# A change to a kernel

A Trainium2 kernel in Tile. Each change is traced through the code before it is run; then its result is given, and at the end why.

## The inputs

From the reference program:

~~~python
D_MODEL = 1024
BATCH = 1
SEQ = 512
DEPTH = 2
N_MIXERS = 3
BLOCK = 128
ROPE_THETA = 500000.0
ROPE_FRAC = 4
EPS = 1e-6
NEG_INF = -1e30
A_HEADS = 8
A_QK_DIM = 128
A_ROPE_DIM = A_QK_DIM // ROPE_FRAC
A_NOPE_DIM = A_QK_DIM - A_ROPE_DIM
A_V_DIM = 128
A_KV_RANK = 256
IDX_HEADS = 16
IDX_DIM = 64
TOPK_MAX = 256
B_HEADS = 16
B_KV_HEADS = 4
B_HEAD_DIM = 64
B_WINDOW = 128
C_HEADS = 8
C_HEAD_DIM = 128
C_BRANCHES = ((128, 1), (512, 4), (2048, 16))
MEM_LEN = 256
MEM_HEADS = 4
MEM_HEAD_DIM = 64
MEM_WIDTH = MEM_HEADS * MEM_HEAD_DIM
D_FF = 2816
CONV_WIDTH = 3
MIX_WIDTH = 1024
OUT_IN = MIX_WIDTH + MEM_WIDTH
A_SPLITS = (A_HEADS * A_QK_DIM, A_KV_RANK, A_ROPE_DIM, IDX_HEADS * IDX_DIM, IDX_DIM, IDX_HEADS, MEM_WIDTH)
B_SPLITS = (B_HEADS * B_HEAD_DIM, B_KV_HEADS * B_HEAD_DIM, B_KV_HEADS * B_HEAD_DIM, MEM_WIDTH)
C_SPLITS = (C_HEADS * C_HEAD_DIM, C_HEADS * C_HEAD_DIM, C_HEADS * C_HEAD_DIM, MEM_WIDTH)
N_A = len(range(0, DEPTH, N_MIXERS))
EXPAND = 2
def setup_inputs(seed=0):
    out = dict(first_inputs(seed))
    for name, value in second_inputs(seed + 1).items():
        if name != "x":
            out[name + "_2"] = value
    return out
def setup_inputs(seed=0):
    import zlib
    import numpy as np
    out = dict(_drawn_inputs(seed))
    spreads = {}
    factors = {'g_mem': 8.0,
     'a_kv_norm': 6.797,
     'b_sinks': 5.94,
     'f_conv_b': 2.875,
     'a_norm_2': 5.295,
     'kv_norm_2': 64.0,
     'cmp_pos_k_2': 58.858,
     'cmp_pos_v_2': 30.176,
     'b_norm_2': 64.0,
     'final_norm_2': 29.799,
     'g_ffn': 3.87}
    for name, (base, spread) in spreads.items():
        noise = np.random.default_rng([zlib.crc32(name.encode()), seed]).standard_normal(out[name].shape)
        drawn = base * np.exp(spread * noise) if base else spread * noise
        out[name] = __import__('jax').numpy.asarray(drawn.astype(out[name].dtype))
    for name, factor in factors.items():
        out[name] = (out[name] * factor).astype(out[name].dtype)
    return out
~~~

## The kernel

This version passes the check below. Parts that the changes do not touch are left out, as marked.

~~~python
from contextlib import ExitStack, contextmanager
import numpy as np
import concourse.bass as bass
import concourse.tile as tile
from concourse import mybir
from concourse._compat import with_exitstack
F32 = mybir.dt.float32
FR = mybir.dt.float32r
I32 = mybir.dt.int32
AF = mybir.ActivationFunctionType
ALU = mybir.AluOpType
AX = mybir.AxisListType
PSUM = bass.MemoryType.PSUM
S = 512
D = 1024
EPS = 1e-6
NEG = -1e30
FILL = -1e37
TAKEN = -3e38
THETA = 500000.0
SWAP8 = list(range(8, 16)) + list(range(0, 8)) + list(range(16, 32))
SWAP16 = list(range(16, 32)) + list(range(0, 16))
_COLS = {}
_n = 0
for _name, _w in (
    ("g_mix0", 8), ("g_mix1", 8), ("g_ffn0", 8), ("g_ffn1", 8), ("g_mem", 8), ("g_final", 8),
    ("a_norm", 8), ("kv_norm", 8), ("b_norm", 8), ("final_norm", 8), ("a_kv_norm", 2),
    ("fcw0", 66), ("fcw1", 66), ("fcb0", 22), ("fcb1", 22), ("scw", 48), ("sinks", 16),
    ("pos_k", 16), ("pos_v", 16), ("inv", 1), ("sgn", 1),
):
    _COLS[_name] = (_n, _w)
    _n += _w
NPAR = _n
ROW_OFF = [0, 128, 384, 768]
PT_OFF = [0, 512, 1024, 896]
WAIT = object()
LOADED = object()
class Queue:
    def __init__(self, kern):
        self.kern = kern
        self.tasks = []
    def add(self, gen, name=None):
        self.tasks.append([gen, name, 0])
    def advance(self, task):
        r = next(task[0])
        if r is LOADED:
            task[2] = 1
            return self.advance(task)
        task[2] += 1
        return r
    def ahead(self):
        if len(self.tasks) > 1 and self.tasks[0][2] > 3 and not self.tasks[1][2] and self.kern.wlive < 2:
            self.tasks[1][2] = 1
            r = next(self.tasks[1][0])
            assert r is LOADED or r is WAIT
    def step(self):
        for n, task in enumerate(self.tasks[:2]):
            try:
                if self.advance(task) is not WAIT:
                    self.ahead()
                    return True
            except StopIteration:
                self.tasks.pop(n)
                return True
        return False
    def fill(self, n):
        while n > 0 and self.tasks and self.step():
            n -= 1
    def until(self, name):
        n = 0
        while any(t[1] == name for t in self.tasks):
            n = 0 if self.step() else n + 1
            assert n < 100
    def drain(self):
        n = 0
        while self.tasks:
            n = 0 if self.step() else n + 1
            assert n < 100
def run(gen):
    for _ in gen:
        pass
def pipeline(heads, skew, queue, fill):
    n = len(heads)
    for i in range(-skew, n):
        if i + skew < n:
            heads[i + skew].scores()
        if i >= 0:
            heads[i].transpose()
        queue.fill(fill)
        if i >= 0:
            heads[i].values()
class Head:
    def __init__(self, scores, transpose, values):
        self.scores, self.transpose, self.values = scores, transpose, values
class Kern:
    def __init__(self, ctx, tc, d, out, npg=58):
        self.tc, self.nc, self.d, self.out = tc, tc.nc, d, out
        pool = lambda name, bufs, **kw: ctx.enter_context(tc.tile_pool(name=name, bufs=bufs, **kw))
        self.const = pool("const", 1)
        self.pgp = pool("pg", npg)
        self.wrp = pool("wr", 3)
        self.whp = pool("wh", 2)
        self.wlp = pool("wl", 2)
        self.smp = pool("sm", 24)
        self.ps_mm = pool("ps_mm", 2, space=PSUM)
        self.ps_s = pool("ps_s", 2, space=PSUM)
        self.ps_t = pool("ps_t", 2, space=PSUM)
        self.ps_o = pool("ps_o", 2, space=PSUM)
        self.wn = 0
        self.wlive = 0
        self.lo_dve = 0
        self.setup()
    @contextmanager
    def attention(self):
        with ExitStack() as es:
            for name, bufs in (("row", 3), ("pth", 2), ("ptl", 2), ("nsa", 1)):
                setattr(self, name + "p", es.enter_context(self.tc.tile_pool(name=name, bufs=bufs)))
            yield
    @contextmanager
    def more_pages(self, n):
        with self.tc.tile_pool(name="yp", bufs=n) as self.yp:
            self.yfree = n
            yield
    def ysplit(self, src):
        hl = []
        for _ in range(2):
            hl.append(self.yp.tile([128, S], FR, tag="y", name="y") if self.yfree else self.page(FR))
            self.yfree = max(0, self.yfree - 1)
        self.split(src, *hl)
        return hl
    def page(self, dt=F32):
        return self.pgp.tile([128, S], dt, tag="pg", name="pg")
    def sm(self, n, dt=F32):
        t = self.smp.tile([128, 16], dt, tag="sm", name="sm")
        return t[:, 0:n]
    def mmt(self):
        return self.ps_mm.tile([128, S], F32, tag="mm", name="mm")
    def st(self):
        return self.ps_s.tile([128, S], F32, tag="s", name="s")
    def tt(self):
        return self.ps_t.tile([128, S], F32, tag="t", name="t")
    def ot(self):
        return self.ps_o.tile([128, S], F32, tag="o", name="o")
    def col(self, name, i=0, n=1):
        c0, w = _COLS[name]
        return self.par[:, c0 + i:c0 + i + n]
    def split(self, src, hi, lo, he="A", le="V"):
        nc = self.nc
        if he == "A":
            nc.scalar.copy(out=hi, in_=src)
        else:
            nc.vector.tensor_copy(out=hi, in_=src)
        e = nc.vector if le == "V" else nc.gpsimd
        e.tensor_tensor(out=lo, in0=src, in1=hi.bitcast(F32), op=ALU.subtract)
    def mul(self, out, a, b, e="V"):
        (self.nc.vector if e == "V" else self.nc.gpsimd).tensor_tensor(out=out, in0=a, in1=b, op=ALU.mult)
    def add(self, out, a, b, e="V"):
        (self.nc.vector if e == "V" else self.nc.gpsimd).tensor_tensor(out=out, in0=a, in1=b, op=ALU.add)
    def mm(self, out, lhsT, rhs, start, stop):
        self.nc.tensor.matmul(out=out, lhsT=lhsT, rhs=rhs, start=start, stop=stop)
    def mm3(self, out, lh, ll, rh, rl, start, stop):
        self.mm(out, lh, rh, start, False)
        self.mm(out, lh, rl, False, False)
        self.mm(out, ll, rh, False, stop)
    def wload(self, dram, c0, cn):
        nc = self.nc
        raw = self.wrp.tile([128, 1024], F32, tag="wr", name="wr")
        nc.sync.dma_start(out=raw[:, 0:cn], in_=dram[:, c0:c0 + cn])
        hi = self.whp.tile([128, 1024], FR, tag="wh", name="wh")
        lo = self.wlp.tile([128, 1024], FR, tag="wl", name="wl")
        self.wn += 1
        dve = self.lo_dve and self.wn % self.lo_dve == 0
        self.split(raw[:, 0:cn], hi[:, 0:cn], lo[:, 0:cn], "A", "V" if dve else "P")
        return hi, lo
    def proj(self, *args, **kw):
        run(self.proj_g(*args, **kw))
    def proj_g(self, ps, dram, rhs, M=128, chunk=8, K=None):
        K = K or len(rhs)
        n = -(-K // chunk)
        per = -(-K // n)
        for c0 in range(0, K, per):
            cn = min(per, K - c0)
            wh, wl = self.wload(dram, c0 * M, cn * M)
            self.wlive += 1
            yield LOADED
            for k in range(cn):
                while c0 + k >= len(rhs):
                    yield WAIT
                rh, rl = rhs[c0 + k]
                sl = slice(k * M, (k + 1) * M)
                self.mm3(ps, wh[:, sl], wl[:, sl], rh, rl, c0 + k == 0, c0 + k == K - 1)
                if k == cn - 1:
                    self.wlive -= 1
                yield
    def setup(self):
        nc, const = self.nc, self.const
        self.par = const.tile([128, NPAR], F32, name="par")
        nc.sync.dma_start(out=self.par, in_=self.d["par"])
        self.ident = const.tile([128, 128], F32, name="ident")
        nc.gpsimd.memset(self.ident, 1.0)
        nc.gpsimd.affine_select(out=self.ident, in_=self.ident, pattern=[[1, 128]], compare_op=ALU.is_equal,
                                fill=0.0, base=0, channel_multiplier=-1)
        self.ones = const.tile([128, 128], F32, name="ones")
        nc.vector.memset(self.ones, 1.0)
        self.mhalf = const.tile([128, 4], F32, name="mhalf")
        nc.vector.memset(self.mhalf, -0.5)
        self.cmask = const.tile([128, S], F32, name="cmask")
        nc.gpsimd.memset(self.cmask, 0.0)
        nc.gpsimd.affine_select(out=self.cmask[:, 384:512], in_=self.cmask[:, 384:512], pattern=[[-1, 128]],
                                compare_op=ALU.is_ge, fill=NEG, base=0, channel_multiplier=1)
        self.bmask = const.tile([128, 256], F32, name="bmask")
        nc.gpsimd.memset(self.bmask, 0.0)
        nc.gpsimd.affine_select(out=self.bmask, in_=self.bmask, pattern=[[-1, 256]],
                                compare_op=ALU.is_ge, fill=NEG, base=128, channel_multiplier=1)
        nc.gpsimd.affine_select(out=self.bmask, in_=self.bmask, pattern=[[1, 256]],
                                compare_op=ALU.is_ge, fill=NEG, base=-1, channel_multiplier=-1)
        self.kmask = const.tile([128, 4, 32], F32, name="kmask")
        nc.gpsimd.memset(self.kmask, 0.0)
        nc.gpsimd.affine_select(out=self.kmask, in_=self.kmask, pattern=[[128, 4], [-16, 32]],
                                compare_op=ALU.is_ge, fill=NEG, base=-31, channel_multiplier=1)
    def rope_tables(self, posf):
        nc = self.nc
        twopi = 2.0 * np.pi
        c1 = 6.28125
        c2 = float(np.round((twopi - c1) * 2 ** 19) / 2 ** 19)
        c3 = float(np.float32(twopi - c1 - c2))
        magic = 12582912.0
        pi = float(np.nextafter(np.float32(np.pi), np.float32(0)))
        ang = self.page()
        nc.vector.tensor_scalar(out=ang, in0=posf, scalar1=self.col("inv"), scalar2=None, op0=ALU.mult)
        both = []
        for shift in (0.25, 0.0):
            k = self.page()
            nc.vector.tensor_scalar(out=k, in0=ang, scalar1=float(np.float32(1 / twopi)), scalar2=shift,
                                    op0=ALU.mult, op1=ALU.add)
            nc.vector.tensor_scalar(out=k, in0=k, scalar1=magic, scalar2=None, op0=ALU.add)
            nc.vector.tensor_scalar(out=k, in0=k, scalar1=-magic, scalar2=None, op0=ALU.add)
            r = self.page()
            for n, c in enumerate((c1, c2, c3)):
                nc.vector.scalar_tensor_tensor(out=r, in0=k, scalar=-c, in1=r if n else ang, op0=ALU.mult, op1=ALU.add)
            if shift:
                nc.vector.tensor_scalar(out=r, in0=r, scalar1=float(np.float32(np.pi / 2)), scalar2=None, op0=ALU.add)
            nc.vector.tensor_scalar(out=r, in0=r, scalar1=pi, scalar2=-pi, op0=ALU.min, op1=ALU.max)
            nc.scalar.activation(out=r, in_=r, func=AF.Sin)
            both.append(r)
        nc.vector.tensor_scalar(out=both[1], in0=both[1], scalar1=self.col("sgn"), scalar2=None, op0=ALU.mult)
        t16, t32 = [], []
        for n, src in enumerate(both):
            p = self.page()
            nc.scalar.copy(out=p[0:64], in_=src[0:64])
            nc.scalar.copy(out=p[64:128], in_=src[0:64])
            t16.append(p)
            p = self.page()
            nc.vector.memset(p[0:96], 1.0 - n)
            nc.scalar.copy(out=p[96:128], in_=src[96:128])
            t32.append(p)
        return t16, t32, both
    def sq_add(self, acc, src, g=None, last=False):
        nc = self.nc
        sq = self.page()
        kw = {} if g is None else {"scale": g}
        nc.scalar.activation(out=sq, in_=src, func=AF.Square, **kw)
        if acc is None:
            return sq
        self.add(acc, acc, sq, "V" if last else "P")
        return acc
    def ms_col(self, acc, nblk, scale, eps=EPS):
        nc = self.nc
        ps = self.st()
        accs = acc if isinstance(acc, list) else [acc]
        for i in range(nblk):
            for n, a in enumerate(accs):
                self.mm(ps[:, 2 * i:2 * i + 2], a[:, 128 * i:128 * i + 128], self.ones[:, 0:2], n == 0, n == len(accs) - 1)
        ms = self.sm(nblk)
        nc.vector.tensor_scalar(out=ms, in0=ps[:, 0:2 * nblk].rearrange("p (i two) -> p i two", two=2)[:, :, 0],
                                scalar1=scale, scalar2=eps, op0=ALU.mult, op1=ALU.add)
        return ms
    def rsqrt(self, ms):
        n = ms.shape[-1]
        rc = self.sm(n)
        self.nc.gpsimd.tensor_tensor(out=rc, in0=ms, in1=self.mhalf[:, 0:n], op=ALU.pow)
        return rc
    def bcast(self, rc):
        nc = self.nc
        n = rc.shape[-1]
        dg = self.page()
        dv = dg[:, 0:128 * n].rearrange("p (i t) -> p i t", i=n)
        self.mul(dv, self.ident[:, None, :].to_broadcast([128, n, 128]), rc.unsqueeze(2).to_broadcast([128, n, 128]))
        ps = self.st()
        self.mm(ps[:, 0:128 * n], self.ones, dg[:, 0:128 * n], True, True)
        rb = self.page()
        nc.scalar.copy(out=rb[:, 0:128 * n], in_=ps[:, 0:128 * n])
        return rb
    def stats(self, acc, nblk=4, scale=1.0 / D):
        rc = self.rsqrt(self.ms_col(acc, nblk, scale))
        return rc, self.bcast(rc)
    def stats_g(self, acc, n1, n2, nblk, scale, done):
        for _ in range(n1):
            yield WAIT
        rc = self.rsqrt(self.ms_col(acc, nblk, scale))
        for _ in range(n2):
            yield WAIT
        done(rc, self.bcast(rc))
    def gsplit(self, x, gname, k):
        nc = self.nc
        g = self.col(gname, k) if isinstance(gname, str) else gname[:, k:k + 1]
        hi, lo = self.page(FR), self.page(FR)
        nc.scalar.activation(out=hi, in_=x, func=AF.Copy, scale=g)
        nc.vector.scalar_tensor_tensor(out=lo, in0=x, scalar=g, in1=hi.bitcast(F32), op0=ALU.mult, op1=ALU.subtract)
        return hi, lo
    def scaled(self, cs, rb, e="V"):
        r = []
        for t in cs:
            p = self.page()
            self.mul(p, t, rb, e)
            r.append(p)
        return r
    def rope(self, ps, cs, masks=(SWAP8,)):
        nc = self.nc
        C, Sn = cs
        sh = self.page()
        n = 128 // len(masks)
        for i, m in enumerate(masks):
            nc.vector.stream_shuffle(out=sh[i * n:(i + 1) * n], in_=ps[i * n:(i + 1) * n], mask=m)
        q = self.page()
        self.mul(q, ps, C)
        self.mul(sh, sh, Sn)
        self.add(q, q, sh)
        return q
    def stack2(self, q, le="V"):
        nc = self.nc
        s0, s1 = self.page(FR), self.page(FR)
        e = nc.vector if le == "V" else nc.gpsimd
        nc.scalar.copy(out=s0[0:64], in_=q[0:64])
        nc.scalar.copy(out=s1[64:128], in_=q[64:128])
        e.tensor_tensor(out=s0[64:128], in0=q[0:64], in1=s0[0:64].bitcast(F32), op=ALU.subtract)
        e.tensor_tensor(out=s1[0:64], in0=q[64:128], in1=s1[64:128].bitcast(F32), op=ALU.subtract)
        return s0, s1
    def rep_split(self, k, r0, hi, lo):
        nc = self.nc
        src = k[r0:r0 + 64]
        o = 64 - r0
        nc.scalar.copy(out=hi[r0:r0 + 64], in_=src)
        nc.scalar.copy(out=hi[o:o + 64], in_=src)
        for b in (r0, o):
            nc.vector.tensor_tensor(out=lo[b:b + 64], in0=src, in1=hi[r0:r0 + 64].bitcast(F32), op=ALU.subtract)
    def score64(self, ps, qs, blk, kh, kl):
        t = slice(128 * blk, 128 * blk + 128)
        self.mm(ps, qs[:, t], kh, True, False)
        self.mm(ps, qs[:, t], kl, False, True)
    def normalise(self, row, r4, segs, e):
        nc = self.nc
        for i, (o, n) in enumerate(segs):
            r = r4[:, i:i + 1]
            if e == "P":
                self.mul(row[:, o:o + n], row[:, o:o + n], r.to_broadcast([128, n]), "P")
            else:
                nc.vector.tensor_scalar(out=row[:, o:o + n], in0=row[:, o:o + n], scalar1=r, scalar2=None, op0=ALU.mult)
    def transpose_rows(self, row, banks):
        nc = self.nc
        th = self.pthp.tile([128, 1280], FR, tag="pth", name="pth")
        tl = self.ptlp.tile([128, 1280], FR, tag="ptl", name="ptl")
        at = 0
        for blocks in banks:
            ps = self.tt()
            for b, o in enumerate(blocks):
                nc.tensor.transpose(out=ps[:, 128 * b:128 * b + 128], in_=row[:, o:o + 128], identity=self.ident)
            n = 128 * len(blocks)
            self.split(ps[:, 0:n], th[:, at:at + n], tl[:, at:at + n])
            at += n
        return th, tl
    CAUSAL_BANKS = [[ROW_OFF[i] for i in range(4)],
                    [ROW_OFF[i] + 128 for i in range(1, 4)] + [ROW_OFF[3] + 384],
                    [ROW_OFF[i] + 256 for i in range(2, 4)]]
    def causal_head(self, score, masks, scale, values, gate=None):
        nc = self.nc
        st = {}
        def scores():
            row = st["row"] = self.rowp.tile([128, 1280], F32, tag="row", name="row")
# ... lines 380 to 395 left out
            nc.vector.reciprocal(out=r4, in_=r4)
            if gate is not None:
                self.mul(r4, r4, gate)
            self.normalise(row, r4, [(ROW_OFF[i], 128 * (i + 1)) for i in range(4)], "P")
        def transpose():
            st["t"] = self.transpose_rows(st["row"], self.CAUSAL_BANKS)
        return Head(scores, transpose, lambda: values(*st["t"]))
    def pv64(self, o, blocks, start, stop):
        n = len(blocks)
        for b, (v, ph, pl, c, w) in enumerate(blocks):
            self.mm(o[:, c:c + w], v, ph, start and b == 0, False)
            self.mm(o[:, c:c + w], v, pl, False, stop and b == n - 1)
    def causal_blocks(self, vs, th, tl):
        return [(vs[j], th[:, PT_OFF[j]:PT_OFF[j] + 512 - 128 * j], tl[:, PT_OFF[j]:PT_OFF[j] + 512 - 128 * j],
                 128 * j, 512 - 128 * j) for j in range(4)]
    def o_add(self, dst, o):
        tmp = self.page()
        self.nc.scalar.copy(out=tmp[0:64], in_=o[64:128])
        self.add(dst, o[0:64], tmp[0:64])
    def fsplit(self, src, le="V"):
        hi, lo = self.page(FR), self.page(FR)
        self.split(src, hi, lo, "A", le)
        return hi, lo
    def mem_load(self):
        self.mem_raw = []
        for kk in range(4):
            p = self.page()
            self.nc.sync.dma_start(out=p.rearrange("p (a t) -> p a t", a=2),
                                   in_=self.d["memT"].rearrange("(k p) t -> p k t", p=128)[:, 2 * kk:2 * kk + 2, :])
            self.mem_raw.append(p)
    def mem_norm(self):
# ... lines 427 to 432 left out
        for kk in range(4):
            hi, lo = self.page(FR), self.page(FR)
            for a in range(2):
                sl = slice(256 * a, 256 * a + 256)
                g = self.col("g_mem", 2 * kk + a)
                nc.scalar.activation(out=hi[:, sl], in_=raw[kk][:, sl], func=AF.Copy, scale=g)
                nc.vector.scalar_tensor_tensor(out=lo[:, sl], in0=raw[kk][:, sl], scalar=g, in1=hi[:, sl].bitcast(F32),
                                               op0=ALU.mult, op1=ALU.subtract)
                hl.append((hi[:, sl], lo[:, sl]))
        self.mem_hl = hl
        def done(rc, rb):
            self.mem_rc, self.mem_rb = rc, rb
        yield from self.stats_g(acc, 4, 6, 2, 1.0 / D, done)
    def mem_kv(self, layer, done):
        nc = self.nc
        kh = [self.page(FR), self.page(FR)]
        kl = [self.page(FR), self.page(FR)]
        for t in range(2):
            ps = self.mmt()
            yield from self.proj_g(ps[:, 0:256], self.d["w_mem_k"][layer, t], self.mem_hl)
            km = self.page()
            self.mul(km[:, 0:256], ps[:, 0:256], self.mem_rb[:, 0:256])
            for a in range(2):
                sl = slice(256 * a, 256 * a + 256)
                self.rep_split(km[:, 0:256], 64 * a, kh[t][:, sl], kl[t][:, sl])
        vs = [self.page(FR) for _ in range(2)]
        chunks = [self.wload(self.d["w_mem_v"][layer], 1024 * c, 1024) for c in range(2)]
        self.wlive += 2
        yield LOADED
        for b in range(2):
            ps = self.mmt()
            t = slice(128 * b, 128 * b + 128)
            for kk in range(8):
                wh, wl = chunks[kk // 4]
                xh, xl = self.mem_hl[kk]
                w = slice(256 * (kk % 4), 256 * (kk % 4) + 256)
                self.mm3(ps[:, 0:256], xh[:, t], xl[:, t], wh[:, w], wl[:, w], kk == 0, kk == 7)
                if kk == 7:
                    self.wlive -= 1
                yield
            v = vs[b].rearrange("p (h two d) -> p h two d", h=4, two=2)
            src = ps[:, 0:256].rearrange("p (h d) -> p h d", h=4)
            rc = self.mem_rc[:, b:b + 1]
            nc.scalar.activation(out=v[:, :, 0, :], in_=src, func=AF.Copy, scale=rc)
            nc.vector.scalar_tensor_tensor(out=v[:, :, 1, :], in0=src, scalar=rc, in1=v[:, :, 0, :].bitcast(F32),
                                           op0=ALU.mult, op1=ALU.subtract)
        done(kh, kl, vs)
    def mem_heads(self, qm, kv, out):
# ... lines 481 to 484 left out
        def head(h):
            t, a = divmod(h, 2)
            sl = slice(256 * a, 256 * a + 256)
            st = {}
            def scores():
                row = st["row"] = self.rowp.tile([128, 1280], F32, tag="row", name="row")
                m4, l4, nm, r4 = self.sm(4), self.sm(4), self.sm(4), self.sm(4)
                for b in range(2):
                    ps = self.st()
                    for c in range(2):
                        self.score64(ps[:, 256 * c:256 * c + 256], qm[t][a], 2 * b + c, kh[t][:, sl], kl[t][:, sl])
                    nc.vector.tensor_reduce(out=m4[:, 2 * b:2 * b + 2], in_=ps.rearrange("p (a k) -> p a k", a=2),
                                            axis=AX.X, op=ALU.max)
# ... lines 498 to 505 left out
            def transpose():
                st["t"] = self.transpose_rows(st["row"], [[256 * i + 128 * j for i in range(4)] for j in range(2)])
            def values():
                th, tl = st["t"]
                o = self.ot()
                self.pv64(o, [(vs[j].rearrange("p (h d) -> p h d", h=4)[:, h, :], th[:, 512 * j:512 * j + 512],
                               tl[:, 512 * j:512 * j + 512], 0, 512) for j in range(2)], True, True)
                if a == 0:
                    ops[t] = self.page()
                self.o_add(ops[t][64 * a:64 * a + 64], o)
                if a == 1:
                    out.append(self.fsplit(ops[t]))
            return Head(scores, transpose, values)
        return [head(h) for h in range(4)]
    def out_proj(self, queue, dram, rhs, K, x, gname=None, g2=None):
        r = {"x": [], "hl": [], "acc": None, "acc2": None}
        def task(m):
            xm = x(m)
            ps = self.mmt()
            yield from self.proj_g(ps, dram[m], rhs, K=K)
            xn = self.page()
            self.add(xn, ps, xm)
            r["x"].append(xn)
            if gname is not None:
                r["hl"].append(self.gsplit(xn, gname, m))
            r["acc"] = self.sq_add(r["acc"], xn, last=m == 7)
            if g2:
                r["acc2"] = self.sq_add(r["acc2"], xn, self.col(g2, m), last=m == 7)
# ... lines 534 to 536 left out
    def mixer_a(self, x, g, pos, put, out_g):
# ... lines 538 to 541 left out
        def first_task(t, bank):
            ps = pst[t] = bank()
            yield from self.proj_g(ps, w[t], hl, K=8)
        banks = [self.mmt, self.tt, self.ot, self.tt, self.ot, self.mmt, self.tt, self.ot, self.mmt]
        queue = Queue(self)
# ... lines 547 to 569 left out
        cs32 = self.scaled(tabs[1], rb, "P")
        put("t16", tabs[0])
        run(first[3])
        for t in range(3, 8):
# ... lines 574 to 581 left out
        widx = self.const.tile([128, 4, 16], F32, name="widx")
# ... lines 583 to 599 left out
        def rotate(t):
            if t < 8:
                qr[t] = self.rope(pst[t], cs16)
        def stack(t):
            if t < 8:
                qi[t] = self.stack2(qr[t])
        left = [0]
        def rounds(n):
            for _ in range(min(n, left[0])):
                for i in range(1, 4):
                    m8 = self.sm(8)
                    a = accs[i][:, 0:128 * (i + 1)]
                    nc.vector.max(out=m8, in_=a)
                    nc.vector.match_replace(out=a, in_to_replace=m8, in_values=a, imm_value=TAKEN)
                left[0] -= 1
                if not left[0]:
                    for i in range(1, 4):
                        a = accs[i][:, 0:128 * (i + 1)]
                        nc.vector.tensor_scalar(out=a, in0=a, scalar1=TAKEN, scalar2=NEG, op0=ALU.not_equal, op1=ALU.mult)
        craw, cacc, kvm, chl = [], [], [], []
        def c_task(t):
            ps = self.mmt()
            for n, p in enumerate(self.proj_g(ps, w[17 + t], hl)):
                if n == 4:
                    rounds(1)
                yield p
            c = self.page()
            self.mul(c, ps, rb)
            craw.append(c)
            cacc.append(self.sq_add(None, c))
        def c_norm(rc, crb):
            for t in range(2):
                cn = self.page()
                nc.vector.scalar_tensor_tensor(out=cn, in0=craw[t], scalar=self.col("a_kv_norm", t), in1=crb, op0=ALU.mult, op1=ALU.mult)
                chl.append(self.fsplit(cn))
        qm, qa, kk, vh = [], {}, {}, {}
        def qm_task(t):
            ps = self.mmt()
            yield from self.proj_g(ps, w[19 + t], hl)
            rounds(1)
            q = self.page()
            self.mul(q, ps, rb)
            qm.append(self.stack2(q))
        def q_task(t):
            ps = self.mmt()
            for n, p in enumerate(self.proj_g(ps, w[9 + t], hl)):
                if n == 4:
                    rounds(1)
                yield p
            rounds(1)
            qa[t] = self.fsplit(self.rope(ps, cs32, (SWAP16,)), "P")
        def v_task(hg):
            wh, wl = self.wload(d["a_w_uv"], 1024 * hg, 1024)
            self.wlive += 1
            yield LOADED
            for b in range(4):
                ps = self.mmt()
                t = slice(128 * b, 128 * b + 128)
                for k in range(2):
                    c = slice(512 * k, 512 * k + 512)
                    self.mm3(ps, chl[k][0][:, t], chl[k][1][:, t], wh[:, c], wl[:, c], k == 0, k == 1)
                    yield
                vh[hg, b] = self.fsplit(ps)
            self.wlive -= 1
        def k_task(hg):
            ukh, ukl = self.wload(d["a_w_uk"], 768 * hg, 768)
            self.wlive += 1
            yield LOADED
            for hh in range(4):
                h = 4 * hg + hh
                ps = self.mmt()
                for k in range(2):
                    c = slice((2 * hh + k) * 96, (2 * hh + k) * 96 + 96)
                    self.mm3(ps[0:96], ukh[:, c], ukl[:, c], chl[k][0], chl[k][1], k == 0, k == 1)
                    yield
                kh, kl = self.page(FR), self.page(FR)
                self.split(ps[0:96], kh[0:96], kl[0:96])
                nc.sync.dma_start(out=kh[96:128].bitcast(F32), in_=krh[96:128].bitcast(F32))
                nc.sync.dma_start(out=kl[96:128].bitcast(F32), in_=krl[96:128].bitcast(F32))
                kk[h] = kh, kl
            self.wlive -= 1
        for t in range(2):
            queue.add(c_task(t), "c")
        queue.add(self.mem_norm())
        queue.add(self.stats_g(cacc, 2, 4, 4, 1.0 / 256, c_norm), "c")
        for t in range(2):
            queue.add(qm_task(t), "qm")
        queue.add(self.mem_kv(0, lambda *a: kvm.extend(a)), "kv")
        for t in range(8):
            queue.add(q_task(t), "q")
        for hg in range(2):
            queue.add(v_task(hg), "v")
        queue.add(self.mem_kv(1, lambda *a: put("kv1", [p for part in a for p in part])), "kv1")
        queue.until(3)
        rotate(1)
        stack(0)
        stack(1)
        for t in range(8):
            indexer(2 * t)
            rotate(t + 2)
            if t < 4:
                queue.until(t + 4)
            else:
                queue.fill(8)
            indexer(2 * t + 1)
            stack(t + 2)
        for i in range(1, 4):
            sl = accs[i][:, 128 * i:128 * i + 128]
            nc.gpsimd.affine_select(out=sl, in_=sl, pattern=[[-1, 128]], compare_op=ALU.is_ge, fill=FILL, base=0,
                                    channel_multiplier=1)
        left[0] = 16
        masks = [self.cmask[:, 384:512]] + [accs[i][:, 0:128 * (i + 1)] for i in range(1, 4)]
        rhs = []
        def head(h):
            hg, hh = divmod(h, 4)
            def score(sp, i, n):
                while h not in kk:
                    assert queue.step()
                t = slice(128 * i, 128 * i + 128)
                qh, ql = qa[h]
                kh, kl = kk[h]
                self.mm(sp, qh[:, t], kh[:, 0:n], True, False)
                self.mm(sp, qh[:, t], kl[:, 0:n], False, False)
                self.mm(sp, ql[:, t], kh[:, 0:n], False, True)
            def values(th, tl):
                o = self.ot()
                c = slice(128 * hh, 128 * hh + 128)
                for j in range(4):
                    q = slice(PT_OFF[j], PT_OFF[j] + 512 - 128 * j)
                    v = vh[hg, j]
                    self.mm3(o[:, 128 * j:512], v[0][:, c], v[1][:, c], th[:, q], tl[:, q], j == 0, j == 3)
                rhs.append(self.fsplit(o))
            return self.causal_head(score, masks, scale, values)
        queue.until("kv")
        queue.fill(8)
        pipeline(self.mem_heads(qm, kvm, rhs), 2, queue, 8)
        for hg in range(2):
            queue.add(k_task(hg), "k")
        queue.until("v")
        res = self.out_proj(queue, d["a_w_out"], rhs, 10, x, out_g)
        queue.fill(6)
        pipeline([head(h) for h in range(8)], 2, queue, 3)
        queue.drain()
        return res
    def mixer_b(self, x, hl, rc, rb, cs16, kv1, out_g):
        nc, d = self.nc, self.d
        scale = 64 ** -0.5
        w = d["b_w_in"]
        cs16 = self.scaled(cs16, rb)
        kh, kl = [], []
        for t in range(2):
            ps = self.mmt()
            self.proj(ps, w[8 + t], hl)
            k = self.rope(ps, cs16)
            for a in range(2):
                h, l = self.page(FR), self.page(FR)
                self.rep_split(k, 64 * a, h, l)
                kh.append(h)
                kl.append(l)
        vs = self.nat_v(d["b_w_v"], hl, rc, 4)
        queue = Queue(self)
        qm, qb, rhs = [], {}, []
        def qm_task(t):
            ps = self.mmt()
            yield from self.proj_g(ps, w[10 + t], hl)
            q = self.page()
            self.mul(q, ps, rb)
            qm.append(self.stack2(q))
        def q_task(t):
            ps = self.mmt()
            yield from self.proj_g(ps, w[t], hl)
            qb[t] = self.stack2(self.rope(ps, cs16), "P")
        ops = {}
        def head(h):
# ... lines 774 to 779 left out
            def scores():
                while t not in qb:
                    assert queue.step()
                row = st["row"] = self.rowp.tile([128, 1280], F32, tag="row", name="row")
# ... lines 784 to 801 left out
            def transpose():
                blk = lambda j, i: off[i] + (0 if i == 0 else 128 * (j - i + 1))
                st["t"] = self.transpose_rows(st["row"], [[blk(0, 0), blk(0, 1), blk(2, 2), blk(2, 3)],
                                                          [blk(1, 1), blk(1, 2), blk(3, 3)]])
            def values():
                th, tl = st["t"]
                o = self.ot()
                v = lambda j: vs[j].rearrange("p (g d) -> p g d", g=4)[:, g, :]
                self.pv64(o, [(v(j), th[:, at:at + n], tl[:, at:at + n], 128 * j, n)
                              for j, at, n in ((0, 0, 256), (2, 256, 256), (1, 512, 256), (3, 768, 128))], True, True)
                if a == 0:
                    ops[t] = self.page()
                self.o_add(ops[t][64 * a:64 * a + 64], o)
                if a == 1:
                    rhs.append(self.fsplit(ops[t]))
# ... lines 817 to 823 left out
        res = self.out_proj(queue, d["b_w_out"], rhs, 10, x, out_g)
        pipeline(self.mem_heads(qm, kv1, rhs) + [head(h) for h in range(16)], 2, queue, 4)
        queue.drain()
        return res
    def nat_v(self, dram, hl, rc, ng):
        nc = self.nc
        N = 64 * ng
        per = 1024 // N
        outs = []
        chunks = [self.wload(dram, 1024 * c, 1024) for c in range(8 // per)]
        for b in range(4):
            ps = self.mmt()
            t = slice(128 * b, 128 * b + 128)
            for k in range(8):
                wh, wl = chunks[k // per]
                c = slice(N * (k % per), N * (k % per) + N)
                self.mm3(ps[:, 0:N], hl[k][0][:, t], hl[k][1][:, t], wh[:, c], wl[:, c], k == 0, k == 7)
            vp = self.page(FR)
            v = vp.rearrange("p (g two d) -> p g two d", g=ng, two=2)
# ... lines 843 to 849 left out
    def conv3(self, dst, src, w, e="V"):
        nc = self.nc
        nc.vector.scalar_tensor_tensor(out=dst[:, 1:S], in0=src[:, 0:S - 1], scalar=w(1), in1=dst[:, 1:S], op0=ALU.mult, op1=ALU.add)
        nc.vector.scalar_tensor_tensor(out=dst[:, 2:S], in0=src[:, 0:S - 2], scalar=w(0), in1=dst[:, 2:S], op0=ALU.mult, op1=ALU.add)
    def ffn(self, layer, x, hl, rb, out_g, g2=None):
# ... lines 855 to 857 left out
        for j in range(22):
# ... lines 859 to 862 left out
            t = self.page()
            cw = lambda i: self.col(f"fcw{layer}", 22 * i + j)
            nc.vector.tensor_scalar(out=t, in0=a, scalar1=cw(2), scalar2=self.col(f"fcb{layer}", j), op0=ALU.mult, op1=ALU.add)
            self.conv3(t, a, cw)
# ... lines 867 to 872 left out
        queue = Queue(self)
# ... lines 874 to 876 left out
    def short_conv(self, x, hl, rb, rb2, out_g):
# ... lines 878 to 880 left out
        for j in range(16):
# ... lines 882 to 888 left out
            t = self.page()
            cw = lambda i: self.col("scw", 16 * i + j)
            nc.vector.tensor_scalar(out=t, in0=c, scalar1=cw(2), scalar2=None, op0=ALU.mult)
            self.conv3(t, c, cw)
# ... lines 893 to 903 left out
        queue = Queue(self)
# ... lines 905 to 907 left out
    def compress(self, name, tiles, hl, rb):
        nc, d = self.nc, self.d
        r = [self.cmpp.tile([128, 2, 544], F32, tag="cr", name="cr") for _ in range(2)]
        for t in range(2):
# ... lines 912 to 914 left out
            for a in range(2):
                p = slice(64 * a, 64 * a + 64)
                self.mul(r[t][0:64, a, 0:512], ps[p], rb[p])
                self.mul(r[t][64:128, a, 0:511], ps[p, 1:512], rb[p, 1:512])
# ... lines 919 to 930 left out
        for m in range(2):
            ps = self.mmt()
            for c in range(2):
                wh, wl = self.wload(d["cmp_w1_" + name][m], 1024 * c, 1024)
                for k in range(8):
                    a = 8 * c + k
                    bh, bl = blk[a // 4]
                    cs = slice(128 * (a % 4), 128 * (a % 4) + 128)
                    self.mm3(ps[:, 0:128], wh[:, 128 * k:128 * k + 128], wl[:, 128 * k:128 * k + 128], bh[:, cs], bl[:, cs], a == 0, a == 15)
            hg = self.page()
            nc.scalar.activation(out=hg[:, 0:128], in_=ps[:, 0:128], func=AF.Gelu_apprx_tanh)
            hid.append(hg)
        return hid
    def nsa(self, x_at, hl, hb, rc, rb, cs16, out_g):
# ... lines 945 to 947 left out
        kch = self.nsap.tile([128, 4, 64], FR, name="kch")
        kcl = self.nsap.tile([128, 4, 64], FR, name="kcl")
        for t in (kch, kcl):
            nc.vector.memset(t.bitcast(F32), 0.0)
        with self.tc.tile_pool(name="cmp", bufs=2) as self.cmpp:
            hid = self.compress("k", 0, hl, rb)
            wh, wl = self.wload(d["cmp_w2_k"], 0, 256)
            ps = self.mmt()
            for m in range(2):
                hh, hlo = self.page(FR), self.page(FR)
                self.split(hid[m][:, 0:128], hh[:, 0:128], hlo[:, 0:128])
                c = slice(128 * m, 128 * m + 128)
                self.mm3(ps[:, 0:128], wh[:, c], wl[:, c], hh[:, 0:128], hlo[:, 0:128], m == 0, m == 1)
            for a in range(2):
                p = slice(64 * a, 64 * a + 64)
                src = ps[p, 0:128].rearrange("p (g n) -> p g n", g=4)
                self.split(src, kch[p, :, 32 * a:32 * a + 32], kcl[p, :, 32 * a:32 * a + 32])
            vc = self.nsap.tile([64, 2, 4, 128], FR, name="vc")
            nc.vector.memset(vc.bitcast(F32), 0.0)
            hid = self.compress("v", 2, hl, rb)
            wh, wl = self.wload(d["cmp_w2_v"], 0, 128)
            hr = []
            for m in range(2):
                hh, hlo = self.page(FR), self.page(FR)
                src = hid[m][:, 0:128].rearrange("p (g n) -> p g n", g=4).unsqueeze(2).to_broadcast([128, 4, 2, 32])
                o4 = lambda t: t[:, 0:256].rearrange("p (g r n) -> p g r n", g=4, r=2)
                self.nc.vector.tensor_copy(out=o4(hh), in_=src)
                self.nc.vector.tensor_tensor(out=o4(hlo), in0=src, in1=o4(hh.bitcast(F32)), op=ALU.subtract)
                hr.append((hh, hlo))
            ps = self.mmt()
            for g in range(4):
                for m in range(2):
                    c = slice(64 * g, 64 * g + 64)
                    self.mm3(ps[0:64, 64 * g:64 * g + 64], hr[m][0][:, c], hr[m][1][:, c], wh[:, 64 * m:64 * m + 64],
                             wl[:, 64 * m:64 * m + 64], m == 0, m == 1)
            for a in range(2):
                p = slice(32 * a, 32 * a + 32)
                self.split(ps[p, 0:256].rearrange("p (g d) -> p g d", g=4), vc[p, a, :, 0:64], vc[p, a, :, 64:128])
        with self.more_pages(3):
# ... lines 987 to 1012 left out
            gate = self.nsap.tile([128, 48, 4], F32, name="gate")
# ... lines 1014 to 1019 left out
            def q_task(t):
                ps = self.mmt()
                yield from self.proj_g(ps, w[t], hl)
                qf = self.page()
                self.mul(qf, ps, rb)
                u = self.fsplit(qf, "P")
                sh = self.page()
                nc.vector.stream_shuffle(out=sh, in_=qf, mask=SWAP8)
                self.mul(sh, sh, cs16[1])
                qr = self.page()
                self.mul(qr, qf, cs16[0])
                self.add(qr, qr, sh)
                qs[t] = u, self.stack2(qr)
            def z_task(t):
                ps = self.mmt()
                yield from self.proj_g(ps, w[8 + t], hl)
                z = self.page()
                self.mul(z, ps, rb)
                th = self.page()
                nc.scalar.activation(out=th, in_=z, func=AF.Tanh, scale=0.5)
                nc.vector.scalar_tensor_tensor(out=z, in0=th, scalar=1.0, in1=z, op0=ALU.add, op1=ALU.mult)
                zs[t] = z
            def cmp_pair(t):
                g = t // 2
                st = {}
                def scores():
                    while t not in qs:
                        assert queue.step()
                    uh, ul = qs[t][0]
                    sp = self.st()
                    for i in range(4):
                        ti = slice(128 * i, 128 * i + 128)
                        self.mm3(sp[:, 64 * i:64 * i + 64], uh[:, ti], ul[:, ti], kch[:, g, :], kcl[:, g, :], True, True)
                    e = st["e"] = self.rowp.tile([128, 1280], F32, tag="row", name="row")
                    ev = e[:, 0:256].rearrange("p (i a n) -> p i a n", i=4, a=2)
# ... lines 1055 to 1068 left out
                def transpose():
                    e = st["e"]
                    tp = self.tt()
                    for i in range(4):
                        nc.tensor.transpose(out=tp[0:64, 128 * i:128 * i + 128], in_=e[:, 64 * i:64 * i + 64], identity=self.ident)
                    ch, cl = self.page(FR), self.page(FR)
                    self.split(tp[0:64], ch[0:64], cl[0:64])
                    os_[t] = ch, cl
                return Head(scores, transpose, lambda: None)
            def branch(h, br):
                t, a = divmod(h, 2)
                g = t // 2
                kh, kl = ks[br]
                def score(sps, i, n):
                    self.score64(sps, qs[t][1][a], i, kh[g][:, 0:n], kl[g][:, 0:n])
                def values(th, tl):
# ... lines 1085 to 1092 left out
                    if br == 1:
# ... lines 1094 to 1097 left out
                        if a == 1:
                            while t not in zs:
                                assert queue.step()
                            self.mul(op, op, zs[t])
# ... lines 1102 to 1117 left out
def model(ctx, tc, d, out, upto=None):
    nc = tc.nc
    K = Kern(ctx, tc, d, out)
    dram = ctx.enter_context(tc.tile_pool(name="dram", bufs=1, space=bass.MemoryType.DRAM))
    got = {}
    def put(name, pages):
        t = dram.tile([128, len(pages), S], F32, name=name)
        for n, p in enumerate(pages):
            nc.sync.dma_start(out=t[:, n], in_=p.bitcast(F32))
        def get(n, dt=F32):
            p = K.page(dt)
            nc.sync.dma_start(out=p.bitcast(F32), in_=t[:, n])
            return p
        got[name] = get
        return get
    three = lambda r: (r["x"], r["hl"], r["acc"])
    def dump(x):
        for m in range(8):
            nc.sync.dma_start(out=out[128 * m:128 * m + 128], in_=x[m])
    def x_in(m):
        p = K.page()
        nc.sync.dma_start(out=p, in_=d["xT"][128 * m:128 * m + 128])
        return p
    with K.attention():
        pos = K.page(I32)
        nc.sync.dma_start(out=pos, in_=d["positions"].to_broadcast([128, S]))
        x, hl, acc = three(K.mixer_a(x_in, "g_mix0", pos, put, "g_ffn0"))
        kv1, t16 = got["kv1"], got["t16"]
    if upto == 1:
        return dump(x)
    rc, rb = K.stats(acc)
    x = put("x0", x)
    with K.more_pages(22):
        x, hl, acc = three(K.ffn(0, x, hl, rb, "g_mix1"))
    if upto == 2:
        return dump(x)
    rc, rb = K.stats(acc)
    x = put("x1", x)
    with K.attention():
        kv1 = [kv1(n, FR) for n in range(6)]
        x, hl, acc = three(K.mixer_b(x, hl, rc, rb, [t16(0), t16(1)], (kv1[0:2], kv1[2:4], kv1[4:6]), "g_ffn1"))
    if upto == 3:
        return dump(x)
    rc, rb = K.stats(acc)
    x = put("x2", x)
    gfa = K.const.tile([128, 8], F32, name="gfa")
    K.mul(gfa, K.col("g_final", 0, 8), K.col("a_norm", 0, 8))
# ... lines 1165 to 1183 left out
    if upto == 4:
        return dump(x1)
    x = put("x3", x1)
    with K.more_pages(22):
        x, hl, acc = three(K.short_conv(x, hl, rb, rb2, "kv_norm"))
    if upto == 5:
        return dump(x)
    rc, rb = K.stats(acc)
    back = put("x4", x)
    with K.attention():
        cs = [K.page(), K.page()]
        for n in range(2):
            nc.sync.dma_start(out=cs[n], in_=d["rope2"][n])
        x, _, acc = three(K.nsa(back, hl, lambda: [K.gsplit(x[m], "b_norm", m) for m in range(8)], rc, rb, cs, None))
    if upto == 6:
        return dump(x)
# ... lines 1200 to 1208 left out
def _stat(w, m=128):
    k, n = w.shape
    t = -(-n // m)
    if t * m != n:
        w = np.concatenate([w, np.zeros((k, t * m - n), w.dtype)], axis=1)
    return np.ascontiguousarray(w.reshape(k // 128, 128, t, m).transpose(2, 1, 0, 3).reshape(t, 128, (k // 128) * m))
def _mov(w):
    k, n = w.shape
    return np.ascontiguousarray(w.reshape(k // 128, 128, n).transpose(1, 0, 2).reshape(128, (k // 128) * n))
def _cols(v):
    return np.ascontiguousarray(np.asarray(v).reshape(-1, 128).T)
def _inv(rot):
    return THETA ** (-np.arange(0, rot, 2, dtype=np.float32) / np.float32(rot)).astype(np.float32)
def _arrays(i):
# ... lines 1223 to 1228 left out
    par = np.zeros((128, NPAR), f)
    def put(name, a):
        c, w = _COLS[name]
        assert a.shape == (128, w), (name, a.shape)
        par[:, c:c + w] = a
    for l in range(2):
        put(f"g_mix{l}", _cols(i["g_mix"][l]))
        put(f"g_ffn{l}", _cols(i["g_ffn"][l]))
        put(f"fcw{l}", _cols(i["f_conv_w"][l].reshape(-1)))
        put(f"fcb{l}", _cols(i["f_conv_b"][l]))
    put("g_mem", _cols(i["g_mem"]))
    put("g_final", _cols(i["g_final"]))
    put("a_norm", _cols(i["a_norm_2"][0]))
    put("kv_norm", _cols(i["kv_norm_2"]))
    put("b_norm", _cols(i["b_norm_2"][0]))
    put("final_norm", _cols(i["final_norm_2"]))
    put("a_kv_norm", _cols(i["a_kv_norm"][0]))
    put("scw", _cols(i["a_conv_w_2"][0].reshape(-1)))
    put("sinks", np.broadcast_to(i["b_sinks"][0][None, :], (128, 16)))
    put("pos_k", _cols(i["cmp_pos_k_2"].reshape(-1)))
    put("pos_v", _cols(i["cmp_pos_v_2"].reshape(-1)))
    inv16, inv32 = _inv(16), _inv(32)
    p = np.zeros((128, 1), f)
    p[0:16, 0] = np.tile(inv16, 2)
    p[96:128, 0] = np.tile(inv32, 2)
    put("inv", p)
    p = np.zeros((128, 1), f)
    p[0:8], p[8:16], p[96:112], p[112:128] = -1, 1, -1, 1
    put("sgn", p)
    d["par"] = par
    ang = np.arange(S, dtype=f)[None, :] * inv16[:, None]
# ... lines 1260 to 1275 left out
    d["a_w_uv"] = np.ascontiguousarray(uv.reshape(128, 2 * 2 * 512))
    back = lambda o: np.concatenate([o[1024:], o[:1024]], axis=0)
    d["a_w_out"] = _stat(back(i["a_w_out"][0]))
    w = i["b_w_in"][0]
# ... lines 1280 to 1302 left out
def kernel(**inputs):
    import concourse.bacc as _bacc
    from concourse.bass_utils import run_bass_kernel_spmd as _run
    nc = _bacc.Bacc("TRN2", target_bir_lowering=False, num_devices=1)
    arrays = {f"in_{k}": v for k, v in _arrays(inputs).items()}
    d = {k[3:]: nc.dram_tensor(k, v.shape, mybir.dt.from_np(v.dtype), kind="ExternalInput").ap() for k, v in arrays.items()}
    out = nc.dram_tensor("out_0_dram", (D, S), F32, kind="ExternalOutput").ap()
    with tile.TileContext(nc) as tc:
        model(tc, d, out)
    r = _run(nc, [arrays], core_ids=[0])
    return np.ascontiguousarray(r.results[0]["out_0_dram"].T)[None]
~~~

## The check

Each version is built for the chip and then run in the instruction-level simulator with its race detector on. The run must end, and the outputs must be finite and agree with the reference within bounds. A version can fail by a data race, a semaphore race, a deadlock, NaN or inf, wrong values, a read of memory that it has not written, or a refusal by the build. The simulator fills memory that was never written with NaN and refuses most reads of bytes that still belong to an earlier tile. Tile gives a tile its slot at its first write; tiles of one tag take their slots in the order in which the code first writes them, while other ready work may be reordered; a deadlock over slots is found when the kernel is built. The race detector takes semaphore waits and drains, with what follows from them, as order. Queue order serves between TensorE's matmuls and transposes, except in the row-tile case below; on another engine it does not order a compute instruction's write after an earlier compute instruction's read, whatever the distance. It also counts as data races, when nothing orders them, two engines on one PSUM bank and 32-partition quadrant, reads included; two matmuls from different row tiles of one tiling mode into one bank and quadrant; and two Pool instructions in which different Q7 cores both read or both write the same 16 partitions, the cores being counted from each operand's start partition. A wait on an engine's compute instruction covers its earlier compute instructions. Most reads of SBUF or PSUM bytes last written under another tensor's name are refused, padding included.

## Change 1, to the kernel above

~~~diff
--- before.py
+++ after.py
@@ -49,7 +49,7 @@
         task[2] += 1
         return r
     def ahead(self):
-        if len(self.tasks) > 1 and self.tasks[0][2] > 3 and not self.tasks[1][2] and self.kern.wlive < 2:
+        if len(self.tasks) > 1 and self.tasks[0][2] > 3 and not self.tasks[1][2] and self.kern.wlive < self.kern.wmax:
             self.tasks[1][2] = 1
             r = next(self.tasks[1][0])
             assert r is LOADED or r is WAIT
@@ -93,21 +93,21 @@
     def __init__(self, scores, transpose, values):
         self.scores, self.transpose, self.values = scores, transpose, values
 class Kern:
-    def __init__(self, ctx, tc, d, out, npg=58):
+    def __init__(self, ctx, tc, d, out, npg=54):
         self.tc, self.nc, self.d, self.out = tc, tc.nc, d, out
         pool = lambda name, bufs, **kw: ctx.enter_context(tc.tile_pool(name=name, bufs=bufs, **kw))
         self.const = pool("const", 1)
         self.pgp = pool("pg", npg)
         self.wrp = pool("wr", 3)
-        self.whp = pool("wh", 2)
-        self.wlp = pool("wl", 2)
+        self.whp = pool("wh", 3)
+        self.wlp = pool("wl", 3)
         self.smp = pool("sm", 24)
         self.ps_mm = pool("ps_mm", 2, space=PSUM)
         self.ps_s = pool("ps_s", 2, space=PSUM)
         self.ps_t = pool("ps_t", 2, space=PSUM)
         self.ps_o = pool("ps_o", 2, space=PSUM)
         self.wn = 0
-        self.wlive = 0
+        self.wlive, self.wmax = 0, 3
         self.lo_dve = 0
         self.setup()
     @contextmanager
@@ -178,20 +178,27 @@
         K = K or len(rhs)
         n = -(-K // chunk)
         per = -(-K // n)
-        for c0 in range(0, K, per):
-            cn = min(per, K - c0)
-            wh, wl = self.wload(dram, c0 * M, cn * M)
+        ws = []
+        def load():
+            c0 = per * len(ws)
+            ws.append(self.wload(dram, c0 * M, (min(K, c0 + per) - c0) * M))
             self.wlive += 1
-            yield LOADED
-            for k in range(cn):
-                while c0 + k >= len(rhs):
-                    yield WAIT
-                rh, rl = rhs[c0 + k]
-                sl = slice(k * M, (k + 1) * M)
-                self.mm3(ps, wh[:, sl], wl[:, sl], rh, rl, c0 + k == 0, c0 + k == K - 1)
-                if k == cn - 1:
-                    self.wlive -= 1
-                yield
+        for k in range(K):
+            if k // per == len(ws):
+                load()
+                if k == 0:
+                    yield LOADED
+            while k >= len(rhs):
+                yield WAIT
+            wh, wl = ws[k // per]
+            rh, rl = rhs[k]
+            sl = slice((k % per) * M, (k % per + 1) * M)
+            self.mm3(ps, wh[:, sl], wl[:, sl], rh, rl, k == 0, k == K - 1)
+            if k % per == 2 and len(ws) < n and self.wlive < self.wmax:
+                load()
+            if k % per == per - 1 or k == K - 1:
+                self.wlive -= 1
+            yield
     def setup(self):
         nc, const = self.nc, self.const
         self.par = const.tile([128, NPAR], F32, name="par")
~~~

### Trace

1. The hunks in order.
 - `ahead`: the limit `wlive < 2` becomes `wlive < self.kern.wmax`.
 - `Kern.__init__`: `npg=58` becomes 54, so tag `pg` (2048 B per slot) loses four slots. Pools `wh` and `wl` go from 2 to 3 slots of 4096 B. `wmax = 3` is new.
 - `proj_g`: the chunk loop becomes one loop over k with a list `ws`. The next chunk is loaded at `k % per == 2` when `wlive < wmax`. Only the first load yields `LOADED`. PSUM tiles, tags and matmul operands keep their names.

2. Space. Four pages free 8192 B per partition, and one extra `wh` plus one extra `wl` take 8192 B. The total is unchanged, so nothing overflows here.

3. Does `proj_g` index correctly? For K=8: n=1, per=8, and k=0 loads, yields `LOADED`, then does matmuls 0 to 7. The `len(ws) < n` test is false, so the yields match the old ones, and `c_task`'s `n == 4` lands on the same k.
 - For K=10: n=2, per=5. At k=0 columns 0..639 are loaded. After k=2, `c0 = 5` loads five blocks. k=5 uses `ws[1]` with slice 0; k=9 stops.
 - For K=22: n=3, per=8. Loads start at blocks 0, 8 and 16, and the last has `min(22, 24) - 16 = 6`. The start flag is `k == 0` and the stop flag `k == K - 1`, so each accumulation group is unbroken. Values hold.

4. Does the accounting of `wlive` hold? A chunk counts +1 at load and -1 at `k % per == per - 1 or k == K - 1`, one decrement even where both tests hold. K=22 decrements at 7, 15 and 21: three loads, three decrements.

5. Can more than three weight tiles be needed at once? A forced load (`k // per == len(ws)`) comes after the task's previous chunk was decremented, so that task then owns one. Another task owns at most two. Prefetches and `ahead` are guarded at 3.
 - `mem_kv` takes two V chunks unguarded beside at most one preloaded tile of the next task: three again. `v_task` and `k_task` take one each.
 - The out-projection tasks that wait on `rhs`: task 0 after k=2 owns two, task 1 owns one, and a k=2 that finds `wlive` at 3 skips. Its task's chunk 1 is then loaded at k=5, after its own chunk 0 closed. Weight slots are sufficient.

6. Does the missing second `LOADED` break `Queue`? `advance` used it only to reset `task[2]` and continue. `ahead` calls a task whose count is 0, and its first yield is still `LOADED` or `WAIT`, so the assertion holds.

7. The other resource is `pg`: 54 slots. Do the live pages still fit? The tight place in printed code is the tail of `mixer_a`. Order there: `queue.until("kv")`, then `pipeline(self.mem_heads(...), 2, queue, 8)`, then `queue.until("v")`. In the queue, "kv1" (`mem_kv(1, ...)`) was added after the two `v_task`s, so it is still unfinished when `until("v")` returns. The `k_task`s stand behind it. Head 0's score executes `while h not in kk: assert queue.step()`, so `mem_kv(1)` is traced before any attention head consumes anything.

8. Pages live when `mem_kv(1)` reaches `km = self.page()` for t=0:
 - `qa[t] = self.fsplit(...)`, 8 heads by 2: 16, all read by later heads.
 - `vh[hg, b] = self.fsplit(ps)`, 8 by 2: 16, all read by later `values`.
 - `chl`, 2 by 2: 4, read by the later `k_task`s.
 - `rhs` from the four memory heads, two pairs: 4, read by the output projection.
 - `mem_hl`, four hi/lo pairs: 8, read by both K and V of `mem_kv(1)`.
 - `mem_rb`: 1.
 - `krh`, `krl`: 2, read in `k_task`.
 - `accs[1..3]`: 3, used as masks by every later head.
 The sum is 54. The allocations of `krh`, `krl` and `accs` are in left-out lines; their being pages is likely, not shown. Without those five the sum is 49.

9. Now run `mem_kv(1)`. At t=0 `km` is page 55, and then `kh[0]`, `kl[0]` are first written. At t=1 `km` comes on top of those: 54 + 2 + 1 = 57.

10. Would 57 contradict the passing 58? After t=1's `km` reads its bank, the V matmuls for b=0 and b=1 can run ahead in the two `mm` banks, using no new page. They release the eight `mem_hl` pages before `kh[1]`, `kl[1]` need slots. So 57 is the true need, and 58 satisfies it, which agrees with the passing version.

11. With 54 slots: `km` for t=0 needs page 55. Can any of the 54 go first? `mem_hl` waits for t=1 and both V blocks. t=0's PSUM tile stays held because `km` is its reader; t=1 takes the other `mm` bank, whose reader is the second `km`; V therefore has no bank. `qa`, `vh`, `chl` and the masks need `kk` pages, which are later in the same tag's order. `rhs` needs the output projection, whose PSUM tiles come later in tag `mm` as well, and which also waits for all heads. Nothing can release a slot: a cycle.

12. If the masks alone are not pages, the count at t=1 is 54 and just fits; if all five are pages it does not. Just earlier, during `q_task`s, `hl` (16), `mem_hl`, `chl`, tables, `rb`, growing `qa` and memory-head pages also run close to 54, so there is little margin elsewhere.

13. Remaining places. In `ffn`, with `more_pages(22)`, the pool is 76: 44 split hidden pages, 16 `hl`, 8 x, one `acc` and a few temporaries come to about 72, which fits as far as printed. In `nsa` the count cannot be formed, since `branch` and the setup are partly left out; its use of `more_pages(3)` shows pressure there too.

14. Weighing. The new loop, its indices and the weight slots close. Races are not newly introduced: Tile still places the waits on each new slot reuse. The fault that stands is the loss of four pages against a need of about 57 in `mixer_a`, a slot deadlock found when the kernel is built. The uncertainty is whether the unseen `accs` and rope-key tiles are pages. The forecast is a deadlock.

Verdict before the run: it deadlocks (chance of passing: 24 in 100).

### Result

The version deadlocked.

~~~text
DeadlockException: Deadlock detected!
Tile pg_2197 (needed by I-2198, InstTensorTensor from kernel.py::156) is waiting for a slot of tag 'pg' (without tag= or offset=, a tile's tag is its name) of pool 'pg' (bufs=54); all of that tag's slots are held by pg_1111, pg_1112, pg_1117, pg_1118, pg_1138, pg_1467, pg_1468, pg_1554, pg_1555, pg_1657, pg_1658, pg_1769, pg_1770, pg_1809, pg_1810, pg_1856, pg_1857, pg_1940, pg_1941, pg_1958, pg_1959, pg_2014, pg_2015, pg_2054, pg_2055, pg_2065, pg_2066, pg_2082, pg_2083, pg_2093, pg_2094, pg_2104, pg_2105, pg_2115, pg_2116, pg_2137, pg_2138, pg_2148, pg_2149, pg_2159, pg_2160, pg_421, pg_422, [cut]
Tile mm_2262 (needed by I-2263, InstMatmult from kernel.py::160) is waiting for a slot of tag 'mm' (without tag= or offset=, a tile's tag is its name) of pool 'ps_mm' (bufs=2); all of that tag's slots are held by mm_2127, mm_2207.
Tile wh_2342 (needed by I-2344, InstTensorCopy from kernel.py::150) is waiting for a slot of tag 'wh' (without tag= or offset=, a tile's tag is its name) of pool 'wh' (bufs=3); all of that tag's slots are held by wh_2174, wh_2252, wh_2258.
Tile wr_2807 (needed by I-2808, InstDMACopy from kernel.py::168) is waiting for a slot of tag 'wr' (without tag= or offset=, a tile's tag is its name) of pool 'wr' (bufs=3); all of that tag's slots are held by wr_2340, wr_2526, wr_2798.
If the tiles on a line above must be live at the same time, raise bufs= for their tag or give some of them another tag.
  line 1317, in kernel: with tile.TileContext(nc) as tc:
~~~

## Trying a fix

Step 11 found it: pg_2197 is the first `km`, waiting on 54 held slots (list cut); mm_2127 and mm_2207 block mm_2262, the V block. This repair restores 58 pages; `wr`'s two spare slots yield the same 8192 B, leaving three `wh`/`wl` slots in place.

~~~diff
--- before.py
+++ after.py
@@ -98,6 +98,6 @@
         pool = lambda name, bufs, **kw: ctx.enter_context(tc.tile_pool(name=name, bufs=bufs, **kw))
         self.const = pool("const", 1)
-        self.pgp = pool("pg", npg)
-        self.wrp = pool("wr", 3)
+        self.pgp = pool("pg", npg + 4)
+        self.wrp = pool("wr", 1)
         self.whp = pool("wh", 3)
         self.wlp = pool("wl", 3)
~~~

Four pages add 8192 B and two fewer `wr` slots remove 8192 B, so the total stays level and the 57 pages of `mixer_a` fit in 58. A raw tile is released by its own split, and `wr`, `wh` and `wl` are filled in one order, so a single raw slot adds no cycle. The risk is that earlier preloads move page claims in left-out code. The margin is one page, but a pass is likely. Chance of passing: 84 in 100.

The patched version passed the check.

The run confirms that 58 pages with one raw slot build and pass, though not on a chip. The patch cures the fault. It gives up two `wr` slots, so a raw load waits until the previous tile has been split. The third `wh` and `wl` slots and the early chunk stay. The 57 pages rest partly on left-out lines for `krh`, `krl` and `accs`. The signature still says `npg=54`, and `npg + 4` corrects it. That a repair must restore 58 pages was too strong: by step 10's count 57 would do, and 58 is only the size that was run.

## Why change 1 failed

Slots of one tag go out at first write in code order, by the check's text. A page need that is one over the pool is therefore fatal when each possible release waits for a later page or a tile of a PSUM tag whose slots are all held by tiles that wait for such a page in turn. Before the change, 58 slots covered the 57 that step 10 counts, which let the V blocks run and release `mem_hl`. The `wh` and `wr` waits are consequences.

On a chip. The build stops while the instructions are being ordered, so no program exists and nothing reaches a chip.

The trace in hindsight. Steps 8, 9 and 11 decided it, and they hold. Step 8 rested on left-out lines for `krh`, `krl` and `accs`, and step 12 kept that doubt; of the 43 visible ids 41 fit the other classes, which leaves 13 of the 54 slots for `mem_hl` and those five. Step 5 fits the message, where three weight tiles are held, likely one preload and two V chunks. Step 10's 57 was not run as a pool size. Step 12's worry over the q stage was a guess; the build got past it. The patched version has 58 slots, so it does not test step 13's margins in `ffn` and `nsa` with 54.

To carry over. When a change trades page slots for other buffers, count the pages live at the most loaded place in code order, then ask whether any holder can be released without a tile that comes later in the same tag, or one of another tag whose slots are all held by tiles that wait for such a tile in turn.
